# A change to a kernel

A Trainium2 kernel in Tile. Each change is traced through the code before it is run; then its result is given, and at the end why.

## The inputs

From the reference program:

~~~python
D_MODEL = 2048
BATCH = 1
SEQ = 256
DEPTH = 2
N_HEADS = 32
N_KV_HEADS = 4
HEAD_DIM = D_MODEL // N_HEADS
GROUP = N_HEADS // N_KV_HEADS
Q_DIM = N_HEADS * HEAD_DIM
KV_DIM = N_KV_HEADS * HEAD_DIM
D_FF = 4 * D_MODEL
WINDOW = 128
MOBA_BLOCK = 256
MOBA_TOPK = 3
MOBA_Q_CHUNK = 16
N_A_LAYERS = (DEPTH + 1) // 2
N_B_LAYERS = DEPTH - N_A_LAYERS
RMS_EPS = 1e-6
NEG_INF = -1e30
kernel_name = "yoco_swa_sink_moba_hybrid"
_drawn_inputs = setup_inputs
def setup_inputs(seed: int = 0) -> dict:
    key = jax.random.key(seed)
    ks = jax.random.split(key, 16)
    f32 = jnp.float32
    def w(k, shape, fan_in):
        return jax.random.normal(k, shape, f32) * (fan_in ** -0.5)
    def gain(k, shape):
        return 1.0 + 0.05 * jax.random.normal(k, shape, f32)
    return {
        "x": jax.random.normal(ks[0], (BATCH, SEQ, D_MODEL), f32),
        "w_qkv_a": w(ks[1], (N_A_LAYERS, D_MODEL, Q_DIM + 2 * KV_DIM), D_MODEL),
        "sinks_a": 0.5 * jax.random.normal(ks[2], (N_A_LAYERS, N_HEADS), f32),
        "w_o_a": w(ks[3], (N_A_LAYERS, Q_DIM, D_MODEL), Q_DIM),
        "kv_norm": gain(ks[4], (D_MODEL,)),
        "w_kv_shared": w(ks[5], (D_MODEL, 2 * KV_DIM), D_MODEL),
        "w_q_b": w(ks[6], (N_B_LAYERS, D_MODEL, Q_DIM), D_MODEL),
        "w_o_b": w(ks[7], (N_B_LAYERS, Q_DIM, D_MODEL), Q_DIM),
        "norm_attn_pre": gain(ks[8], (DEPTH, D_MODEL)),
        "norm_attn_post": gain(ks[9], (DEPTH, D_MODEL)),
        "norm_mlp_pre": gain(ks[10], (DEPTH, D_MODEL)),
        "norm_mlp_post": gain(ks[11], (DEPTH, D_MODEL)),
        "w_up": w(ks[12], (DEPTH, D_MODEL, D_FF), D_MODEL),
        "w_down": w(ks[13], (DEPTH, D_FF, D_MODEL), D_FF),
    }
def setup_inputs(seed=0):
    import zlib
    import numpy as np
    out = dict(_drawn_inputs(seed))
    spreads = {}
    factors = {}
    for name, (base, spread) in spreads.items():
        noise = np.random.default_rng([zlib.crc32(name.encode()), seed]).standard_normal(out[name].shape)
        drawn = base * np.exp(spread * noise) if base else spread * noise
        out[name] = __import__('jax').numpy.asarray(drawn.astype(out[name].dtype))
    for name, factor in factors.items():
        out[name] = (out[name] * factor).astype(out[name].dtype)
    return out
~~~

## The kernel

This version passes the check below. Lines that stand in the diff are not repeated here, as marked.

~~~python
from contextlib import ExitStack
import numpy as np
import concourse.bass as bass
import concourse.tile as tile
from concourse import mybir
from concourse.masks import make_identity
from concourse._compat import with_exitstack
F32 = mybir.dt.float32
F32R = mybir.dt.float32r
BF16 = mybir.dt.bfloat16
AF = mybir.ActivationFunctionType
ALU = mybir.AluOpType
AX = mybir.AxisListType
P = 128
T = 256
NH = 2
D = 2048
KT = D // P
H = 32
HKV = 4
G = H // HKV
HD = 64
KVD = HKV * HD
FF = 8192
# ... lines 25 to 33 stand in the diff
    nc = tc.nc
    pool = ctx.enter_context(tc.tile_pool(name="pool", bufs=1))
    psum = ctx.enter_context(tc.tile_pool(name="psum", bufs=4, space=bass.MemoryType.PSUM))
    def bank(tag, name):
        return psum.tile([P, 512], F32, tag=tag, name=name)
# ... lines 39 to 46 stand in the diff
    make_identity(nc, ident)
    eps = pool.tile([P, 1], F32, name="eps")
    nc.vector.memset(eps, EPS)
    graw = pool.tile([5 * KT, P], F32, name="graw")
    gsrc = [n_attn_pre[0], n_mlp_pre[0], kv_norm, n_attn_pre[1], n_mlp_pre[1]]
    for i, g in enumerate(gsrc):
        nc.scalar.dma_start(graw[i * KT:(i + 1) * KT], g.rearrange("(k p) -> k p", p=P))
    gcol = pool.tile([P, 5 * KT], F32, name="gcol")
    gps = bank("b", "gps")
    nc.tensor.transpose(gps[:, :5 * KT], graw, ident[:5 * KT, :5 * KT])
    nc.vector.tensor_copy(gcol, gps[:, :5 * KT])
    near = pool.tile([P, T], F32, name="near")
    full = pool.tile([P, T], F32, name="full")
    nc.gpsimd.iota(full, pattern=[[1, T]], base=-P, channel_multiplier=-1,
                   allow_small_or_imprecise_dtypes=True)
    nc.gpsimd.affine_select(out=full, in_=full, pattern=[[-1, T]], compare_op=ALU.is_ge, fill=MASKED,
                            base=P, channel_multiplier=1)
    nc.gpsimd.affine_select(out=near, in_=full, pattern=[[1, T]], compare_op=ALU.is_ge, fill=MASKED,
# ... lines 65 to 87 stand in the diff
        nc.vector.scalar_tensor_tensor(s[:, 4:5], s[:, 2:3], s[:, 2:3], s[:, 3:4], op0=ALU.mult, op1=ALU.mult)
        nc.vector.tensor_scalar(s[:, 4:5], s[:, 4:5], -0.5, 1.5, op0=ALU.mult, op1=ALU.add)
# ... lines 90 to 137 stand in the diff
        t = tiles[k // 4][:, k % 4]
        return t[:, hf * P:(hf + 1) * P], t[:, T + hf * P:T + (hf + 1) * P]
    def mm_tok(ps, xh, xl, wh, wl, first, last):
# ... lines 141 to 148 stand in the diff
                mm_tok(acc[hf], *halves(xT, k, hf), hl[0][:, j], hl[1][:, j], k == 0, k == KT - 1)
# ... lines 150 to 175 stand in the diff
        for g in range(HKV):
            a = slice((g % 2) * HD, (g % 2) * HD + HD)
            b = slice(HD - (g % 2) * HD, P - (g % 2) * HD)
            src = pk[a, (g // 2) * T:(g // 2 + 1) * T]
            nc.scalar.activation(ks[a, g, 0], src, AF.Copy)
            nc.scalar.activation(ks[b, g, 0], src, AF.Copy)
# ... lines 182 to 191 stand in the diff
                for f in range(4):
                    o = acc[f // 2][:, (f % 2) * T:(f % 2 + 1) * T]
                    fs = slice(f * P, (f + 1) * P)
                    nc.tensor.matmul(o, hi[:, j, fs], t[:, :T], start=(k == 0 and f % 2 == 0), stop=False,
                                     skip_group_check=True)
# ... lines 197 to 206 stand in the diff
                nc.scalar.activation(q[a, e], src[a], AF.Copy, scale=0.125)
                nc.vector.scalar_tensor_tensor(q[b, e], src[a], 0.125, q[a, e].bitcast(F32),
# ... lines 209 to 313 stand in the diff
                nc.tensor.transpose(pt[:, j * P:(j + 1) * P], h[:, j * P:(j + 1) * P], ident)
            pt4 = pt.rearrange("p (j t) -> p j t", t=P)
# ... lines 316 to 325 stand in the diff
                    k = 2 * i + j
                    t = xT[k // 4][:, k % 4]
                    nc.tensor.matmul(acc[f], hi[:, j, fs], t, start=(k == 0), stop=False, skip_group_check=True)
                    nc.tensor.matmul(acc[f][:, :T], lo[:, j, fs], t[:, :T], start=False, stop=(k == KT - 1),
                                     skip_group_check=True)
        for f in range(4):
            s = pool.tile([P, T], F32, tag="kb", bufs=4, name="us")
# ... lines 333 to 409 stand in the diff
def kernel(**inputs):
    import concourse.bacc as _bacc
    from concourse.bass_utils import run_bass_kernel_spmd as _run
    nc = _bacc.Bacc("TRN2", target_bir_lowering=False, num_devices=1)
    arrays, args = {}, []
    for name in _INS:
        a = np.ascontiguousarray(inputs[name])
        arrays[f"in_{name}_dram"] = a
        args.append(nc.dram_tensor(f"in_{name}_dram", a.shape, mybir.dt.from_np(a.dtype), kind="ExternalInput").ap())
    for i, (shape, dtype) in enumerate(_OUTS):
        dt = mybir.dt.from_np(np.dtype(dtype))
        args.append(nc.dram_tensor(f"out_{i}_dram", shape, dt, kind="ExternalOutput").ap())
    with tile.TileContext(nc) as tc:
        trunk(tc, *args)
    r = _run(nc, [arrays], core_ids=[0])
    return r.results[0]["out_0_dram"]
~~~

## The check

Each version is built for the chip and then run in the instruction-level simulator with its race detector on. The run must end, and the outputs must be finite and agree with the reference within bounds. A version can fail by a data race, a semaphore race, a deadlock, NaN or inf, wrong values, a read of memory that it has not written, or a refusal by the build. The simulator fills memory that was never written with NaN and refuses most reads of bytes that still belong to an earlier tile. Tile gives a tile its slot at its first write; tiles of one tag take their slots in the order in which the code first writes them, while other ready work may be reordered; a deadlock over slots is found when the kernel is built.

## Change 1, to the kernel above

~~~diff
--- before.py
+++ after.py
@@ -25,9 +25,15 @@
 FB = 2048
 EPS = 1e-6
 STAG = 5
-WBUFS = 6
+HBUFS = 7
+RBUFS = 9
+QBUFS = 6
+BBUFS = 3
+POOL_NORM = 2
+SCORES = (2, 5)
+TURNS = ((9, 10), (13, 16))
 SLOPES = [float(s) for s in np.exp2(-8.0 * np.arange(1, H + 1, dtype=np.float32) / H).astype(np.float32)]
-MASKED = -1e33
+MASKED = -1e32
 @with_exitstack
 def trunk(ctx: ExitStack, tc: tile.TileContext, x, w_qkv_a, sinks_a, w_o_a, kv_norm, w_kv_shared,
           w_q_b, w_o_b, n_attn_pre, n_attn_post, n_mlp_pre, n_mlp_post, w_up, w_down, out):
@@ -39,8 +45,8 @@
     xs = []
     for hf in range(NH):
         t = pool.tile([P, D], F32, tag="res", bufs=2, name=f"x{hf}")
-        for c in range(2):
-            cs = slice(c * 1024, (c + 1) * 1024)
+        for c in range(4):
+            cs = slice(c * 512, (c + 1) * 512)
             nc.sync.dma_start(t[:, cs], x[0, hf * P:(hf + 1) * P, cs])
         xs.append(t)
     ident = pool.tile([P, P], F32, name="ident")
@@ -65,23 +71,27 @@
                             base=-1, channel_multiplier=-1)
     sink = pool.tile([P, H], F32, name="sink")
     nc.scalar.dma_start(sink, bass.AP(tensor=sinks_a.tensor, offset=sinks_a.offset, ap=[[0, P], [1, H]]))
-    nsink = pool.tile([P, H], F32, name="nsink")
-    nc.vector.tensor_scalar(nsink, sink, -1.0, None, op0=ALU.mult)
-    nsplit = [0]
-    def weights(src, shape):
-        raw = pool.tile([P, *shape], F32, tag="raw", bufs=3, name="raw")
-        hi = pool.tile([P, *shape], F32R, tag="hi", bufs=WBUFS, name="hi")
-        lo = pool.tile([P, *shape], F32R, tag="lo", bufs=WBUFS, name="lo")
+    def weights(src, shape, gain=None):
+        lo = pool.tile([P, *shape], F32R, tag="lo", bufs=RBUFS, name="lo")
+        hi = pool.tile([P, *shape], F32R, tag="hi", bufs=HBUFS, name="hi")
+        raw = lo.bitcast(F32)
         nc.sync.dma_start(raw, src)
-        nc.scalar.activation(hi, raw, AF.Copy)
-        nc.vector.tensor_sub(lo, raw, hi.bitcast(F32))
-        nsplit[0] += 1
+        if gain is None:
+            nc.scalar.activation(hi, raw, AF.Copy)
+            nc.vector.tensor_sub(lo, raw, hi.bitcast(F32))
+        else:
+            for i in range(shape[0]):
+                c = gain[0] * KT + gain[1] + i
+                g = gcol[:, c:c + 1]
+                nc.scalar.activation(hi[:, i], raw[:, i], AF.Copy, scale=g)
+                nc.vector.scalar_tensor_tensor(lo[:, i], raw[:, i], g, hi[:, i].bitcast(F32),
+                                               op0=ALU.mult, op1=ALU.subtract)
         return hi, lo
     def rows(w, k0, nk, c0, nc_):
         return w[k0 * P:(k0 + nk) * P, c0:c0 + nc_].rearrange("(k p) n -> p k n", p=P)
-    def rstd_of(parts, n):
-        s = pool.tile([P, 6], F32, tag="stat", bufs=8, name="stat")
-        nc.vector.reduce_sum(s[:, 0:1], parts[:, :n], axis=AX.X)
+    def rstd_of(parts):
+        s = pool.tile([P, 6], F32, tag="stat", bufs=12, name="stat")
+        nc.vector.reduce_sum(s[:, 0:1], parts, axis=AX.X)
         nc.scalar.activation(s[:, 1:2], s[:, 0:1], AF.Ln, bias=eps, scale=1.0 / D)
         nc.scalar.activation(s[:, 2:3], s[:, 1:2], AF.Exp, scale=-0.5)
         nc.vector.tensor_scalar(s[:, 3:4], s[:, 0:1], 1.0 / D, EPS, op0=ALU.mult, op1=ALU.add)
@@ -90,48 +100,34 @@
         nc.vector.tensor_mul(s[:, 5:6], s[:, 2:3], s[:, 4:5])
         return s[:, 5:6]
     def square_sum(acc, src):
-        junk = pool.tile([P, 1024], BF16, tag="junk", bufs=1, name="junk")
-        nc.scalar.activation(junk[:, :src.shape[-1]], src, AF.Square, accum_out=acc)
+        junk = pool.tile([P, 512], BF16, tag="junk", bufs=2, name="junk")
+        nc.scalar.activation(junk, src, AF.Square, accum_out=acc)
     def parts_tile():
-        return pool.tile([P, 4], F32, tag="parts", bufs=6, name="parts")
-    def post_norm(hf, src, gain):
+        return pool.tile([P, 4], F32, tag="parts", bufs=8, name="parts")
+    def x_rstd(hf):
         a = parts_tile()
-        for c in range(2):
-            square_sum(a[:, c:c + 1], src[:, c * 1024:(c + 1) * 1024])
-        r = rstd_of(a, 2)
-        b = parts_tile()
+        for c in range(4):
+            square_sum(a[:, c:c + 1], xs[hf][:, c * 512:(c + 1) * 512])
+        return rstd_of(a)
+    def add_normed(hf, ug, parts, each):
+        r = rstd_of(parts)
         for c in range(4):
             cs = slice(c * 512, (c + 1) * 512)
-            nc.vector.scalar_tensor_tensor(src[:, cs], src[:, cs], r, gain[:, cs], op0=ALU.mult, op1=ALU.mult)
-            nc.gpsimd.tensor_add(xs[hf][:, cs], xs[hf][:, cs], src[:, cs])
-            square_sum(b[:, c:c + 1], xs[hf][:, cs])
-        return b, 4
-    def x_parts(hf):
-        a = parts_tile()
-        for c in range(2):
-            square_sum(a[:, c:c + 1], xs[hf][:, c * 1024:(c + 1) * 1024])
-        return a, 2
-    def scaled(hf, parts):
-        r = rstd_of(*parts)
-        t = pool.tile([P, D], F32, tag="acc", bufs=2, name="scaled")
-        for c in range(4):
-            cs = slice(c * 512, (c + 1) * 512)
-            nc.vector.tensor_scalar(t[:, cs], xs[hf][:, cs], r, None, op0=ALU.mult)
-        return t
-    def to_T(hf, t, dsts, ps_tag):
-        for q in range(4):
-            pt = bank(ps_tag, f"pt{q}")
+            nc.vector.scalar_tensor_tensor(xs[hf][:, cs], ug[:, cs], r, xs[hf][:, cs], op0=ALU.mult, op1=ALU.add)
+            each(hf, c)
+    def to_T(dst, name):
+        def each(hf, c):
+            if not dst:
+                dst.extend(act_tiles("x", name))
+            pt = bank("b", f"pt{c}")
             for j in range(4):
-                k = 4 * q + j
-                nc.tensor.transpose(pt[:, j * P:(j + 1) * P], t[:, k * P:(k + 1) * P], ident)
-            for tiles, gi in dsts:
-                for j in range(4):
-                    g = gcol[:, gi * KT + 4 * q + j:gi * KT + 4 * q + j + 1]
-                    hi = tiles[q][:, j, hf * P:(hf + 1) * P]
-                    lo = tiles[q][:, j, T + hf * P:T + (hf + 1) * P]
-                    nc.scalar.activation(hi, pt[:, j * P:(j + 1) * P], AF.Copy, scale=g)
-                    nc.vector.scalar_tensor_tensor(lo, pt[:, j * P:(j + 1) * P], g, hi.bitcast(F32),
-                                                   op0=ALU.mult, op1=ALU.subtract)
+                k = 4 * c + j
+                nc.tensor.transpose(pt[:, j * P:(j + 1) * P], xs[hf][:, k * P:(k + 1) * P], ident)
+            pt4 = pt.rearrange("p (j t) -> p j t", t=P)
+            hi = dst[c][:, :, hf * P:(hf + 1) * P]
+            nc.scalar.activation(hi, pt4, AF.Copy)
+            nc.vector.tensor_sub(dst[c][:, :, T + hf * P:T + (hf + 1) * P], pt4, hi.bitcast(F32))
+        return each
     def act_tiles(tag, name):
         return [pool.tile([P, 4, 2 * T], F32R, tag=tag, bufs=4, name=f"{name}{i}") for i in range(4)]
     def halves(tiles, k, hf):
@@ -141,8 +137,8 @@
         nc.tensor.matmul(ps, xh, wh, start=first, stop=False)
         nc.tensor.matmul(ps, xh, wl, start=False, stop=False)
         nc.tensor.matmul(ps, xl, wh, start=False, stop=last)
-    def kv_proj(xT, w, c0, tags):
-        acc = [bank(tags[hf], f"kv{hf}") for hf in range(NH)]
+    def head_proj(xT, w, c0, gi):
+        acc = [bank("a", f"kv{hf}") for hf in range(NH)]
         def step(hf, i, hl):
             for j in range(2):
                 k = 2 * i + j
@@ -150,26 +146,27 @@
         n = KT // 2
         head = []
         for i in range(min(STAG, n)):
-            head.append(weights(rows(w, 2 * i, 2, c0, 512), (2, 512)))
+            head.append(weights(rows(w, 2 * i, 2, c0, 512), (2, 512), (gi, 2 * i)))
             step(0, i, head[i])
         for i, hl in enumerate(head):
             step(1, i, hl)
         for i in range(STAG, n):
-            hl = weights(rows(w, 2 * i, 2, c0, 512), (2, 512))
+            hl = weights(rows(w, 2 * i, 2, c0, 512), (2, 512), (gi, 2 * i))
             for hf in range(NH):
                 step(hf, i, hl)
         return acc
-    def kv_evac(acc):
+    def kv_evac(acc, r):
         ks = pool.tile([P, HKV, 2, T], F32R, tag="k", bufs=1, name="ks")
         vs = []
         pk = bank("b", "pk")
         for hf in range(NH):
             kt = pool.tile([P, KVD], F32, tag="kb", bufs=4, name="ktok")
-            nc.scalar.activation(kt, acc[hf][:, :KVD], AF.Copy)
+            nc.scalar.activation(kt, acc[hf][:, :KVD], AF.Copy, scale=r[hf])
             v = pool.tile([P, HKV, 2, HD], F32R, tag="v", bufs=2, name="vs")
             src = acc[hf][:, KVD:].rearrange("p (g d) -> p g d", d=HD)
-            nc.scalar.activation(v[:, :, 0, :], src, AF.Copy)
-            nc.vector.tensor_sub(v[:, :, 1, :], src, v[:, :, 0, :].bitcast(F32))
+            nc.scalar.activation(v[:, :, 0, :], src, AF.Copy, scale=r[hf])
+            nc.vector.scalar_tensor_tensor(v[:, :, 1, :], src, r[hf], v[:, :, 0, :].bitcast(F32),
+                                           op0=ALU.mult, op1=ALU.subtract)
             vs.append(v)
             for j in range(2):
                 nc.tensor.transpose(pk[:, j * T + hf * P:j * T + (hf + 1) * P], kt[:, j * P:(j + 1) * P], ident)
@@ -182,10 +179,10 @@
             nc.vector.tensor_sub(ks[a, g, 1], src, ks[a, g, 0].bitcast(F32))
             nc.vector.tensor_sub(ks[b, g, 1], src, ks[a, g, 0].bitcast(F32))
         return ks, vs
-    def q_proj(xT, w, g):
+    def q_proj(xT, w, g, gi):
         acc = [bank("a", f"q{i}") for i in range(2)]
         for i in range(KT // 2):
-            hi, lo = weights(rows(w, 2 * i, 2, g * 512, 512), (2, 512))
+            hi, lo = weights(rows(w, 2 * i, 2, g * 512, 512), (2, 512), (gi, 2 * i))
             for j in range(2):
                 k = 2 * i + j
                 t = xT[k // 4][:, k % 4]
@@ -197,10 +194,11 @@
                     nc.tensor.matmul(o, hi[:, j, fs], t[:, T:], start=False, stop=False, skip_group_check=True)
                     nc.tensor.matmul(o, lo[:, j, fs], t[:, :T], start=False, stop=(k == KT - 1),
                                      skip_group_check=True)
+                rounds(1)
         qs = []
         for f in range(4):
             src = acc[f // 2][:, (f % 2) * T:(f % 2 + 1) * T]
-            q = pool.tile([P, 2, T], F32R, tag="q", bufs=4, name=f"qs{f}")
+            q = pool.tile([P, 2, T], F32R, tag="q", bufs=QBUFS, name=f"qs{f}")
             for e in range(2):
                 a = slice(e * HD, e * HD + HD)
                 b = slice(HD - e * HD, P - e * HD)
@@ -209,105 +207,169 @@
                                                op0=ALU.mult, op1=ALU.subtract)
             qs.append(q)
         return qs
-    def attention(g, qs, ks, vs, oT, dist, with_sink):
-        for qb in range(2):
+    agenda, clock = [], [0]
+    def plan(after, fn):
+        agenda.append((clock[0] + after, len(agenda), fn))
+    def rounds(n):
+        for _ in range(n):
+            clock[0] += 1
+            due = sorted(e for e in agenda if e[0] <= clock[0])
+            for e in due:
+                agenda.remove(e)
+                e[2]()
+    def attention(g, qs, ks, vs, oT, dist, with_sink, r, std):
+        def scores(qb, hp):
             nk = P * (qb + 1)
-            k0 = T - nk
-            pr = pool.tile([P, G, T], F32, tag="acc", bufs=2, name="pr")
-            for hp in range(G // 2):
-                ps = bank("b", "sc")
-                for e in range(2):
-                    h = 2 * hp + e
-                    o = ps[:, e * T:(e + 1) * T]
-                    lhs = qs[hp][:, e, qb * P:(qb + 1) * P]
-                    nc.tensor.matmul(o, lhs, ks[:, g, 0], start=True, stop=False)
-                    nc.tensor.matmul(o, lhs, ks[:, g, 1], start=False, stop=True)
-                    nc.vector.scalar_tensor_tensor(pr[:, h, :nk], dist[:, k0:], SLOPES[g * G + h], o[:, :nk],
-                                                   op0=ALU.mult, op1=ALU.add)
-            st = pool.tile([P, 4, G], F32, tag="st", bufs=4, name="st")
-            nmax, ssum, es, rs = (st[:, i] for i in range(4))
-            nc.vector.reduce_max(nmax, pr[:, :, :nk], axis=AX.X, negate=True)
+            if hp == 0:
+                pr[qb] = pool.tile([P, G, T], F32, tag="acc", bufs=2, name="pr")
+                st[qb] = pool.tile([P, 5, G], F32, tag="st", bufs=4, name="st")
+            ps = bank("b", "sc")
+            for e in range(2):
+                h = 2 * hp + e
+                gh = g * G + h
+                o = ps[:, e * T:(e + 1) * T]
+                lhs = qs[hp][:, e, qb * P:(qb + 1) * P]
+                bias = pool.tile([P, T], F32, tag="bias", bufs=BBUFS, name="bias")
+                nc.gpsimd.tensor_scalar(bias[:, :nk], dist[:, T - nk:], std[qb], SLOPES[gh], op0=ALU.mult, op1=ALU.mult)
+                nc.tensor.matmul(o, lhs, ks[:, g, 0], start=True, stop=False)
+                nc.tensor.matmul(o, lhs, ks[:, g, 1], start=False, stop=True)
+                nc.vector.tensor_tensor_reduce(pr[qb][:, h, :nk], o[:, :nk], bias[:, :nk], r[qb],
+                                               sink[:, gh:gh + 1] if with_sink else MASKED,
+                                               ALU.add, ALU.max, st[qb][:, 0, h:h + 1])
+        def softmax(qb):
+            nk = P * (qb + 1)
+            mx, nmax, ssum, es, rs = (st[qb][:, i] for i in range(5))
+            nc.vector.tensor_scalar(nmax, mx, -1.0, None, op0=ALU.mult)
             if with_sink:
-                hs = slice(g * G, (g + 1) * G)
-                nc.vector.tensor_tensor(nmax, nmax, nsink[:, hs], op=ALU.min)
-                nc.vector.tensor_add(es, nmax, sink[:, hs])
+                nc.vector.tensor_sub(es, sink[:, g * G:(g + 1) * G], mx)
                 nc.scalar.activation(es, es, AF.Exp)
             for h in range(G):
-                nc.scalar.activation(pr[:, h, :nk], pr[:, h, :nk], AF.Exp, bias=nmax[:, h:h + 1],
-                                     accum_out=ssum[:, h:h + 1])
+                p = pr[qb][:, h, :nk]
+                nc.scalar.activation(p, p, AF.Exp, bias=nmax[:, h:h + 1], accum_out=ssum[:, h:h + 1])
             if with_sink:
                 nc.vector.tensor_add(ssum, ssum, es)
             nc.vector.reciprocal(rs, ssum)
             for h in range(G):
-                nc.vector.tensor_scalar(pr[:, h, :nk], pr[:, h, :nk], rs[:, h:h + 1], None, op0=ALU.mult)
+                p = pr[qb][:, h, :nk]
+                eng = nc.gpsimd if h % 4 < POOL_NORM else nc.vector
+                eng.tensor_scalar(p, p, rs[:, h:h + 1], None, op0=ALU.mult)
+        def turn(qb, b, kb):
+            pt = bank("b", "pT")
+            for j in range(4):
+                nc.tensor.transpose(pt[:, j * P:(j + 1) * P], pr[qb][:, 4 * b + j, kb * P:(kb + 1) * P], ident)
+            ph = pool.tile([P, 512], F32R, tag="pT", bufs=4, name="ph")
+            pl = pool.tile([P, 512], F32R, tag="pT", bufs=4, name="pl")
+            nc.scalar.activation(ph, pt, AF.Copy)
+            nc.vector.tensor_sub(pl, pt, ph.bitcast(F32))
+            pT[qb, b, kb] = ph, pl
+        def mix(qb, b):
+            po = bank("b", "po")
+            for kb in range(qb + 1):
+                ph, pl = pT.pop((qb, b, kb))
+                v = vs[kb][:, g].rearrange("p a d -> p (a d)")
+                nc.tensor.matmul(po, v, ph, start=(kb == 0), stop=False)
+                nc.tensor.matmul(po, v, pl, start=False, stop=(kb == qb))
+            po4 = po.rearrange("p (a e t) -> p a e t", e=2, t=P)
+            tmp = pool.tile([P, 2, P], F32, tag="kb", bufs=4, name="otmp")
+            o = pool.tile([P, 2, P], F32, tag="kb", bufs=4, name="ofull")
+            for e in range(2):
+                a = slice(e * HD, e * HD + HD)
+                c = slice(HD - e * HD, P - e * HD)
+                nc.scalar.activation(tmp[a], po4[c, :, e], AF.Copy)
+                nc.vector.tensor_add(o[a], po4[a, :, e], tmp[a])
+            hi = oT[g][:, 2 * b:2 * b + 2, qb * P:(qb + 1) * P]
+            lo = oT[g][:, 2 * b:2 * b + 2, T + qb * P:T + (qb + 1) * P]
+            nc.scalar.activation(hi, o, AF.Copy)
+            nc.vector.tensor_sub(lo, o, hi.bitcast(F32))
+        pr, st, pT = {}, {}, {}
+        for qb in range(2):
+            for hp in range(G // 2):
+                plan(SCORES[qb] + hp, lambda qb=qb, hp=hp: scores(qb, hp))
+            plan(SCORES[qb] + G // 2, lambda qb=qb: softmax(qb))
             for b in range(2):
-                po = bank("b", "po")
                 for kb in range(qb + 1):
-                    pt = bank("b", "pT")
-                    for j in range(4):
-                        nc.tensor.transpose(pt[:, j * P:(j + 1) * P], pr[:, 4 * b + j, kb * P:(kb + 1) * P], ident)
-                    ph = pool.tile([P, 512], F32R, tag="pT", bufs=4, name="ph")
-                    pl = pool.tile([P, 512], F32R, tag="pT", bufs=4, name="pl")
-                    nc.scalar.activation(ph, pt, AF.Copy)
-                    nc.vector.tensor_sub(pl, pt, ph.bitcast(F32))
-                    v = vs[kb][:, g].rearrange("p a d -> p (a d)")
-                    nc.tensor.matmul(po, v, ph, start=(kb == 0), stop=False)
-                    nc.tensor.matmul(po, v, pl, start=False, stop=(kb == qb))
-                po4 = po.rearrange("p (a e t) -> p a e t", e=2, t=P)
-                tmp = pool.tile([P, 2, P], F32, tag="kb", bufs=4, name="otmp")
-                o = pool.tile([P, 2, P], F32, tag="kb", bufs=4, name="ofull")
-                for e in range(2):
-                    a = slice(e * HD, e * HD + HD)
-                    c = slice(HD - e * HD, P - e * HD)
-                    nc.scalar.activation(tmp[a], po4[c, :, e], AF.Copy)
-                    nc.vector.tensor_add(o[a], po4[a, :, e], tmp[a])
-                hi = oT[g][:, 2 * b:2 * b + 2, qb * P:(qb + 1) * P]
-                lo = oT[g][:, 2 * b:2 * b + 2, T + qb * P:T + (qb + 1) * P]
-                nc.scalar.activation(hi, o, AF.Copy)
-                nc.vector.tensor_sub(lo, o, hi.bitcast(F32))
-    def o_proj(oT, w, acc):
-        for p in range(2):
-            ps = [[bank("a", f"o{hf}{c}") for c in range(2)] for hf in range(NH)]
-            def step(hf, k, hl):
-                for c in range(2):
-                    cs = slice(c * 512, (c + 1) * 512)
-                    mm_tok(ps[hf][c], *halves(oT, k, hf), hl[0][:, cs], hl[1][:, cs], k == 0, k == KT - 1)
-            def evac(hf):
-                for c in range(2):
-                    c0 = p * 1024 + c * 512
-                    nc.scalar.activation(acc[hf][:, c0:c0 + 512], ps[hf][c], AF.Copy)
-            ahead = STAG if p else 1
-            tail = []
-            for k in range(KT):
-                hl = weights(w[k * P:(k + 1) * P, p * 1024:(p + 1) * 1024], (1024,))
-                if k < KT - ahead:
-                    for hf in range(NH):
-                        step(hf, k, hl)
-                else:
-                    step(0, k, hl)
-                    tail.append((k, hl))
-            evac(0)
-            for k, hl in tail:
+                    plan(TURNS[qb][b] + kb, lambda qb=qb, b=b, kb=kb: turn(qb, b, kb))
+                plan(TURNS[qb][b] + qb + 2, lambda qb=qb, b=b: mix(qb, b))
+    def col_pass(xT, w, r0, p, tag, ahead, evac, between=None):
+        ps = [[bank(tag, f"o{hf}{c}") for c in range(2)] for hf in range(NH)]
+        def step(hf, k, hl):
+            for c in range(2):
+                cs = slice(c * 512, (c + 1) * 512)
+                mm_tok(ps[hf][c], *halves(xT, k, hf), hl[0][:, cs], hl[1][:, cs], k == 0, k == KT - 1)
+        tail = []
+        for k in range(KT):
+            r = r0 + k * P
+            hl = weights(w[r:r + P, p * 1024:(p + 1) * 1024], (1024,))
+            step(0, k, hl)
+            rounds(1)
+            if k < KT - ahead:
                 step(1, k, hl)
-            evac(1)
-    def mlp(xT, wu, wd, acc):
-        for fb in range(FF // FB):
+                rounds(1)
+            else:
+                tail.append((k, hl))
+        for c in range(2):
+            evac(0, 2 * p + c, ps[0][c])
+        if between:
+            between()
+        for k, hl in tail:
+            step(1, k, hl)
+        for c in range(2):
+            evac(1, 2 * p + c, ps[1][c])
+    def o_proj(oT, w, gain, each):
+        grow = gain_row(gain)
+        ug = accumulators("ug")
+        parts = [parts_tile() for _ in range(NH)]
+        def evac(hf, c, ps):
+            cs = slice(c * 512, (c + 1) * 512)
+            square_sum(parts[hf][:, c:c + 1], ps)
+            nc.vector.tensor_mul(ug[hf][:, cs], ps, grow[:, cs])
+        col_pass(oT, w, 0, 0, "a", 1, evac)
+        col_pass(oT, w, 0, 1, "a", STAG, evac, lambda: add_normed(0, ug[0], parts[0], each))
+        add_normed(1, ug[1], parts[1], each)
+    def mlp(xT, wu, wd, gi, gain, r_of, each):
+        grow = gain_row(gain)
+        acc = accumulators("mlp")
+        parts = [parts_tile() for _ in range(NH)]
+        r = rb = None
+        nb = FF // FB
+        for fb in range(nb):
             hT = act_tiles("o", f"h{fb}")
             for j in range(4):
                 c0 = fb * FB + j * 512
                 if fb == 0 and j == 0:
-                    up_tok(xT, wu, c0, hT[j])
+                    u = head_proj(xT, wu, c0, gi)
+                    r = [r_of(hf) for hf in range(NH)]
+                    rb = over_partitions(r)
+                    up_tok(u, r, hT[j])
                 else:
-                    up_feat(xT, wu, c0, hT[j], "b" if j % 2 == 0 else "a")
-            down(hT, wd, fb, acc)
-    def split_h(h, hi, lo):
-        nc.scalar.activation(hi, h, AF.Copy)
-        nc.vector.tensor_sub(lo, h, hi.bitcast(F32))
-    def up_tok(xT, w, c0, hT):
-        acc = kv_proj(xT, w, c0, "aa")
+                    up_feat(xT, wu, c0, gi, rb, hT[j], "b" if j % 2 == 0 else "a")
+            def evac(hf, c, ps, fb=fb):
+                a = acc[hf][:, c * 512:(c + 1) * 512]
+                if fb == 0:
+                    nc.scalar.activation(a, ps, AF.Copy)
+                else:
+                    nc.vector.tensor_add(a, ps, a)
+                if fb == nb - 1:
+                    square_sum(parts[hf][:, c:c + 1], a)
+                    nc.gpsimd.tensor_mul(a, a, grow[:, c * 512:(c + 1) * 512])
+            last = fb == nb - 1
+            col_pass(hT, wd, fb * FB, 0, "b", 1, evac)
+            col_pass(hT, wd, fb * FB, 1, "a", STAG if last else 1, evac,
+                     (lambda: add_normed(0, acc[0], parts[0], each)) if last else None)
+        add_normed(1, acc[1], parts[1], each)
+    def over_partitions(r):
+        pr = bank("b", "rbp")
+        for hf in range(NH):
+            w = pool.tile([P, P], F32, tag="rw", bufs=2, name="rw")
+            nc.vector.tensor_copy(w, r[hf].to_broadcast([P, P]))
+            nc.tensor.transpose(pr[:, hf * P:(hf + 1) * P], w, ident)
+        rb = pool.tile([P, T], F32, tag="rb", bufs=1, name="rb")
+        nc.vector.tensor_copy(rb, pr[:, :T])
+        return rb
+    def up_tok(acc, r, hT):
         for hf in range(NH):
             h = pool.tile([P, 512], F32, tag="pT", bufs=4, name="htok")
-            nc.scalar.activation(h, acc[hf], AF.Relu)
+            nc.scalar.activation(h, acc[hf], AF.Relu, scale=r[hf])
             nc.vector.tensor_mul(h, h, h)
             pt = bank("b", "hpt")
             for j in range(4):
@@ -316,10 +378,10 @@
             hi = hT[:, :, hf * P:(hf + 1) * P]
             nc.scalar.activation(hi, pt4, AF.Copy)
             nc.vector.tensor_sub(hT[:, :, T + hf * P:T + (hf + 1) * P], pt4, hi.bitcast(F32))
-    def up_feat(xT, w, c0, hT, tag):
+    def up_feat(xT, w, c0, gi, rb, hT, tag):
         acc = [bank(tag, f"u{f}") for f in range(4)]
         for i in range(KT // 2):
-            hi, lo = weights(rows(w, 2 * i, 2, c0, 512), (2, 512))
+            hi, lo = weights(rows(w, 2 * i, 2, c0, 512), (2, 512), (gi, 2 * i))
             for f in range(4):
                 fs = slice(f * P, (f + 1) * P)
                 for j in range(2):
@@ -333,77 +395,42 @@
             h = pool.tile([P, T], F32, tag="kb", bufs=4, name="uh")
             nc.scalar.activation(s, acc[f][:, T:], AF.Copy)
             nc.vector.tensor_add(s, acc[f][:, :T], s)
-            nc.vector.scalar_tensor_tensor(h, s, 0.0, s, op0=ALU.max, op1=ALU.mult)
-            split_h(h, hT[:, f, :T], hT[:, f, T:])
-    def down(hT, w, fb, acc):
-        last = fb == FF // FB - 1
-        ps = [[bank("ab"[hf], f"d{hf}{c}") for c in range(4)] for hf in range(NH)]
-        def step(hf, i, hl):
-            k, p = divmod(i, 2)
-            for c in range(2):
-                cs = slice(c * 512, (c + 1) * 512)
-                mm_tok(ps[hf][2 * p + c], *halves(hT, k, hf), hl[0][:, cs], hl[1][:, cs], k == 0, k == KT - 1)
-        def evac(hf):
-            for c in range(4):
-                a = acc[hf][:, c * 512:(c + 1) * 512]
-                if fb == 0:
-                    nc.scalar.activation(a, ps[hf][c], AF.Copy)
-                else:
-                    nc.vector.tensor_add(a, ps[hf][c], a)
-        n = 2 * KT
-        ahead = STAG if last else 2
-        tail = []
-        for i in range(n):
-            k, p = divmod(i, 2)
-            r = fb * KT + k
-            hl = weights(w[r * P:(r + 1) * P, p * 1024:(p + 1) * 1024], (1024,))
-            if i < n - ahead:
-                for hf in range(NH):
-                    step(hf, i, hl)
-            else:
-                step(0, i, hl)
-                tail.append((i, hl))
-        evac(0)
-        for i, hl in tail:
-            step(1, i, hl)
-        evac(1)
+            nc.gpsimd.scalar_tensor_tensor(h, s, 0.0, rb, op0=ALU.max, op1=ALU.mult)
+            nc.vector.tensor_mul(h, h, h)
+            nc.scalar.activation(hT[:, f, :T], h, AF.Copy)
+            nc.vector.tensor_sub(hT[:, f, T:], h, hT[:, f, :T].bitcast(F32))
     def gain_row(g):
-        t = pool.tile([P, D], F32, tag="grow", bufs=1, name="grow")
+        t = pool.tile([P, D], F32, tag="k", bufs=1, name="grow")
         nc.scalar.dma_start(t, bass.AP(tensor=g.tensor, offset=g.offset, ap=[[0, P], [1, D]]))
         return t
     def accumulators(name):
         return [pool.tile([P, D], F32, tag="acc", bufs=2, name=f"{name}{hf}") for hf in range(NH)]
-    xT = act_tiles("x", "xa")
+    def store(hf, c):
+        cs = slice(c * 512, (c + 1) * 512)
+        nc.sync.dma_start(out[0, hf * P:(hf + 1) * P, cs], xs[hf][:, cs])
+    xT = []
     for hf in range(NH):
-        to_T(hf, scaled(hf, x_parts(hf)), [(xT, 0)], "ab"[hf])
-    q_w, q_x, q_sink, q_dist = w_qkv_a[0], xT, True, near
-    kv = kv_proj(xT, w_qkv_a[0], D, "ab")
-    for layer in range(2):
-        ks, vs = kv_evac(kv)
+        for c in range(4):
+            to_T(xT, "xa0")(hf, c)
+    layers = [(w_qkv_a[0], D, 0, w_qkv_a[0], 0, True, near, w_o_a[0]),
+              (w_kv_shared, 0, 2, w_q_b[0], 3, False, full, w_o_b[0])]
+    for layer, (w_kv, c_kv, g_kv, w_q, g_q, with_sink, dist, w_o) in enumerate(layers):
+        kv = head_proj(xT, w_kv, c_kv, g_kv)
+        r = [x_rstd(hf) for hf in range(NH)]
+        std = []
+        for hf in range(NH):
+            s = pool.tile([P, 1], F32, tag="std", bufs=2, name="std")
+            nc.vector.reciprocal(s, r[hf])
+            std.append(s)
+        ks, vs = kv_evac(kv, r)
         oT = act_tiles("o", f"o{layer}")
         for g in range(HKV):
-            attention(g, q_proj(q_x, q_w, g), ks, vs, oT, q_dist, q_sink)
-        grow = gain_row(n_attn_post[layer])
-        acc = accumulators(f"mix{layer}")
-        o_proj(oT, (w_o_a, w_o_b)[layer][0], acc)
-        xT = act_tiles("x", f"xm{layer}")
-        for hf in range(NH):
-            to_T(hf, scaled(hf, post_norm(hf, acc[hf], grow)), [(xT, 1 + 3 * layer)], "b")
-        grow = gain_row(n_mlp_post[layer])
-        acc = accumulators(f"mlp{layer}")
-        mlp(xT, w_up[layer], w_down[layer], acc)
-        if layer == 0:
-            xkv = act_tiles("o", "xkv")
-            q_x = act_tiles("x", "xq")
-            for hf in range(NH):
-                t = scaled(hf, post_norm(hf, acc[hf], grow))
-                to_T(hf, t, [(xkv, 2), (q_x, 3)], "ab"[hf])
-            q_w, q_sink, q_dist = w_q_b[0], False, full
-            kv = kv_proj(xkv, w_kv_shared, 0, "ab")
-        else:
-            for hf in range(NH):
-                post_norm(hf, acc[hf], grow)
-                nc.sync.dma_start(out[0, hf * P:(hf + 1) * P, :], xs[hf])
+            attention(g, q_proj(xT, w_q, g, g_q), ks, vs, oT, dist, with_sink, r, std)
+        xT = []
+        o_proj(oT, w_o, n_attn_post[layer], to_T(xT, f"xm{layer}"))
+        xm, xT = xT, []
+        mlp(xm, w_up[layer], w_down[layer], 1 + 3 * layer, n_mlp_post[layer], x_rstd,
+            to_T(xT, "xa1") if layer == 0 else store)
 _INS = ["x", "w_qkv_a", "sinks_a", "w_o_a", "kv_norm", "w_kv_shared", "w_q_b", "w_o_b", "norm_attn_pre",
         "norm_attn_post", "norm_mlp_pre", "norm_mlp_post", "w_up", "w_down"]
 _OUTS = [((1, T, D), "float32")]
~~~

### Trace

1. The diff in order.
   - Constants: `WBUFS` becomes `HBUFS = 7` and `RBUFS = 9`; `QBUFS`, `BBUFS`, `POOL_NORM`, `SCORES`, `TURNS` are new; `MASKED` becomes -1e32.
   - `x` loads in four pieces; `nsink` goes.
   - `weights`: the DMA lands in a bitcast of `lo`; a norm gain may be folded in.
   - `rstd_of`, `square_sum`, `x_rstd`, `add_normed`, `to_T`: normalisation is deferred, and the raw `xs` is transposed.
   - `head_proj`, `kv_evac`, `q_proj`: take `gi` and `r`.
   - `attention`: work is deferred through `plan`/`rounds`; a reduce with running max is used.
   - `col_pass`, `o_proj`, `mlp`: two column passes on tags "a" and "b".
   - `over_partitions`, `up_feat`: `r` is spread as a row.
   - `gain_row` moves to tag "k"; the main loop is rewritten.

2. `weights`. `nc.sync.dma_start(raw, src)` writes the bytes of `lo`, `hi` is made from `raw`, then `tensor_sub(lo, raw, ...)` rewrites them in place. Could `lo` be overwritten before `hi` reads it? The subtraction reads `hi`, so it follows the activation. Input and output start at the same address and step alike, so no partial overlap arises. With a gain, `c = gain[0] * KT + gain[1] + i`: for `gi` 3 and `2*i` = 14 the columns are 62 and 63, inside 80. `gcol[p, k]` holds the gain of row k·128+p, which is the row in that partition. This closes.

3. Live weights. `head_proj` holds STAG = 5 pairs, and `col_pass` with `ahead = STAG` holds 5, against 7 `hi` and 9 `lo`. Both fit.

4. Space, in bytes per partition, with small tiles rounded to 32: res 16384, ident 512, eps 32, graw 512, gcol 320, near and full 2048, sink 128, lo 36864, hi 28672, stat 384, junk 2048, parts 256, x 32768, o 32768, k 8192, kb 4096, v 4096, pT 8192, q 12288, bias 3072, acc 16384, st 640, rw 1024, rb 1024, std 64. The sum is 212768. The Trainium skill's SBUF page gives about 208 KiB usable, that is 212992. It fits with little to spare; any unseen scratch in `make_identity` does not show here.

5. `rounds` sorts the tuples `(time, len(agenda), fn)` that `plan` appends. Could two agree in both numbers and compare functions? Within one call the length only grows. The first call makes indices 0 to 19. `q_proj` runs 16 rounds (`rounds(1)` is inside `for j`). Left over are the turn at +17 (index 18) and the mix at +19 (index 19). The next call starts at index 2; its entries at +18 and +19 carry 2 and 3. No tie appears, and later calls only shift the indices by two.

6. Order inside one group: scores of block 0 at 2–5, softmax 6, turns at 9 and 10, mixes 11 and 12. Block 1 has scores 5–8, softmax 9, turns 13, 14, mix 16, turns 16, 17, mix 19. Tag "pT" has four slots: the turns at 9 and 10 fill them and are consumed by 12; 13 and 14 fill them again. At 16 the mix has the smaller index, so it precedes the turn. The next group's turns come at 25. `pr` of the next group is first written at 18 and 21, after the old blocks' last reads at 10 and 17. This holds.

7. After group 3, are `oT` tiles written before `o_proj` reads them? The first pass makes two rounds per k up to k = 14. Group 2's remainder runs at rounds 1 and 3, before k = 8. Group 3's last mix is at round 19, during k = 9; `oT[3]` is first read at k = 12, after 24 rounds. Writes precede reads, and the agenda is empty by the pass's end.

8. `grow` has tag "k" with one buffer, and `o_proj` issues its DMA while group 3's scores still have to read `ks`. Can this deadlock? The slot goes to `grow` only after every access to `ks`, including those emitted later. Those scores need `qs`, `bias`, `pr`, a "b" bank; none waits on `grow`, whose first reader is `evac(0)` after k = 15. Other ready work may pass the waiting DMA, so no cycle exists. The MLP's `grow` waits for the last `evac(1)` of `o_proj`, earlier in the code, and the next `ks` follows that MLP.

9. The reduce computes `(o + bias) * r` with `bias = dist * std * slope` and `std = 1/r`, so `o*r + dist*slope`; the keys already carry their own `r`, and q is raw times 0.125. The running max starts at the sink or at -1e32. Masked scores are at least 1e32·0.0039 ≈ 4e29 below zero, finite, and exp gives 0. `nmax = -mx` feeds the exponent and `es = exp(sink - mx)` joins the sum. One input is PSUM and one SBUF, with pointer scalars apart, as the PSUM page allows on VectorE. The acceptance of a pointer `scale` depends on an unprinted builder.

10. Operands of the printed GpSimd calls: `bias`, `dist`, `std`, `pr`, `rs`, `h`, `s`, `rb`, `a`, `grow`, `near` and `full` are all in SBUF, so its ban on PSUM is met. `s` in `up_feat` is copied out first.

11. Banks. `head_proj` takes two "a" banks and `q_proj` two; `col_pass` four. In `o_proj` the deferred attention and `to_T` use "b", leaving the four "a" banks alone. In the MLP, `up_feat` j = 3 uses "a", pass 0 "b", pass 1 "a" with transposes in "b". No holder waits on a later one.

12. Values. `add_normed` squares `ps` before the gain and adds `ug * r` into `xs`. In the last feed-forward block, `square_sum` reads `a` before the GpSimd multiply; Tile orders that overwrite. `relu(s)·rb` squared matches `Relu(scale=r)` squared. `over_partitions` transposes a broadcast column, giving `r[token]` along the row in every partition. `x_rstd` reads `xs` before `add_normed` changes it, and twelve `stat` slots outlast `r`.

13. Tag "x": `xT` is last read in group 3's projection, `xm` in the last `up_feat`; the new tiles are first written in `between()` of the second column pass that follows. The list is filled before `mlp` or the next layer reads it.

14. No fault follows from the printed lines. The riskiest access is the `grow` DMA into the slot `ks` still holds; it closes because the pending scores need nothing from `grow` and its first reader comes after them. Residual doubt lies in the narrow margin and the new operand forms. The forecast is a pass.

Verdict before the run: it passes the check (chance of passing: 74 in 100).

### Result

The version was refused by the build.

~~~text
ValueError: I-3496: Engine Pool is invalid for TensorScalarPtr instruction. Must be DVE. A scalar_tensor_tensor runs only on the Vector engine (DVE), and the compiler refuses the program. Use nc.vector.scalar_tensor_tensor
  line 450, in kernel: trunk(tc, *args)
  line 432, in trunk: mlp(xm, w_up[layer], w_down[layer], 1 + 3 * layer, n_mlp_post[layer], x_rstd,
  line 345, in mlp: up_feat(xT, wu, c0, gi, rb, hT[j], "b" if j % 2 == 0 else "a")
  line 398, in up_feat: nc.gpsimd.scalar_tensor_tensor(h, s, 0.0, rb, op0=ALU.max, op1=ALU.mult)
~~~

## Trying a fix

The build refuses a `TensorScalarPtr` instruction on engine Pool: a `scalar_tensor_tensor` is accepted only on the Vector engine. The call at line 398, in `up_feat`, reached from `mlp`, computes `h` as the larger of `s` and 0.0, times `rb`. Change 1 set it off: the old line used `nc.vector` with `s` as second tensor, and the new one takes `rb` and also moves to `nc.gpsimd`. Step 10 checked only that the operands lie in SBUF, not whether Pool accepts the operation. A repair has to keep the ReLU and the factor `rb` and issue them on an accepted engine. Naming `nc.vector` does this in one instruction. The other printed `scalar_tensor_tensor` calls already use `nc.vector`; the Pool calls left are `iota`, `affine_select`, `tensor_scalar` and `tensor_mul`.

~~~diff
--- before.py
+++ after.py
@@ -396,5 +396,5 @@
             nc.scalar.activation(s, acc[f][:, T:], AF.Copy)
             nc.vector.tensor_add(s, acc[f][:, :T], s)
-            nc.gpsimd.scalar_tensor_tensor(h, s, 0.0, rb, op0=ALU.max, op1=ALU.mult)
+            nc.vector.scalar_tensor_tensor(h, s, 0.0, rb, op0=ALU.max, op1=ALU.mult)
             nc.vector.tensor_mul(h, h, h)
             nc.scalar.activation(hT[:, f, :T], h, AF.Copy)
~~~

The same operands and operations are issued on the required engine, and both tensors start at partition 0 in SBUF. No tile or byte is added, so the slot counts and the 212768-byte total stay. `attention` was traced before `mlp`, so its Pool `tensor_scalar` and its reduce got past their builders. Still unseen are the later `gpsimd.tensor_mul`, the narrow margin and the deferred order around `grow`. A pass is the likelier outcome. Chance of passing: 76 in 100.

The patched version was refused by the build.

~~~text
DOES NOT COMPILE: [INTERNAL_ERROR] [NCC_INLA001] Unhandled exception with message: === BIR verification failed ===
Reason: Instruction output is consumed by FP32r matmult I-169 but is not rounded to FP32r
Instruction: I-163
Opcode: DMACopy
Instruction Source: (DMACopy: I-163)Source Kernel "kernel:"File "kernel.py",line 78
Output index: 0
Argument AP:
Access Pattern: [[1024,128],[512,2],[1,512]]
Offset: 0
Memory Location: {lo_161}@SB<0,69216>(128x4096)#Internal DebugInfo: <lo_161||[128, 2, 512]>
[cut]
~~~

### A second try, on top of the first

The first cause was right: the Pool refusal is gone, and a fault that it hid now shows. DMACopy I-163, at line 78, writes `lo_161`, a [128, 2, 512] tile, and FP32r matmul I-169 consumes that location. Line 78 is likely `nc.sync.dma_start(raw, src)`. Change 1 made `raw` a bitcast of `lo`, so the DMA puts unrounded F32 there. The later Vector write into `lo` does not satisfy the verifier. Step 2 checked only order and overlap. One repair is to land the DMA in an F32 tile that no matmul reads; rounding `raw` itself would lose the low part. The 7 `hi` and 9 `lo` slots fill 65536 bytes. Four `raw`, six `hi` and six `lo` fill the same, and cover the 5 held pairs.

~~~diff
--- before.py
+++ after.py
@@ -26,6 +26,6 @@
 EPS = 1e-6
 STAG = 5
-HBUFS = 7
-RBUFS = 9
+HBUFS = 6
+RBUFS = 4
 QBUFS = 6
 BBUFS = 3
@@ -73,7 +73,7 @@
     nc.scalar.dma_start(sink, bass.AP(tensor=sinks_a.tensor, offset=sinks_a.offset, ap=[[0, P], [1, H]]))
     def weights(src, shape, gain=None):
-        lo = pool.tile([P, *shape], F32R, tag="lo", bufs=RBUFS, name="lo")
+        lo = pool.tile([P, *shape], F32R, tag="lo", bufs=HBUFS, name="lo")
         hi = pool.tile([P, *shape], F32R, tag="hi", bufs=HBUFS, name="hi")
-        raw = lo.bitcast(F32)
+        raw = pool.tile([P, *shape], F32, tag="raw", bufs=RBUFS, name="raw")
         nc.sync.dma_start(raw, src)
         if gain is None:
~~~

Only the activation and the Vector subtraction read `raw`, and every write into `lo` is now an F32R output of a compute instruction. The 16 weight slots keep the total at 212768 bytes. Six pairs hold the 5 kept back by STAG, as in the kernel before the change. The `grow` DMA shares a slot with `ks` but is a separate F32 tile. Another verifier rule or a fault in the run may still be hidden. Chance of passing: 77 in 100.

The patched version passed the check.

The pass confirms both faults and shows that the space total fits; the patched version was not run on a chip. The patch cures both for the check. It gives up Pool for the ReLU product, the DMA into `lo`'s bytes, one `hi` slot and three `lo` slots. "Step 2 checked only order and overlap" is false: it also recounted the `gcol` columns.

## Why change 1 failed

Two rules of the build decide the case, and both come from its messages. An instruction has to exist on the engine that it names, wherever its operands lie. And when a DMA from a kernel input writes a tile that an FP32r matmul consumes, it has to round to FP32r; one that lands F32 bytes there is refused, even though a rounding write follows it.

Before the change, `nc.vector` on the ReLU line met the first rule. A separate F32 tile of tag "raw" met the second: the DMA wrote only that, and `lo` was written only by `nc.vector.tensor_sub`.

A pointer scalar on Pool is not what was refused: the passing version keeps `nc.gpsimd.tensor_scalar` with `std[qb]` and with `rs[:, h:h + 1]`.

On a chip. The build refuses this version, so no program exists and nothing reaches a chip.

The trace in hindsight. Step 10's statement is true, but not enough: it never asked whether Pool accepts each instruction. The printed code gave a hint, not a proof: every other `scalar_tensor_tensor`, in `weights`, `rstd_of`, `add_normed`, `kv_evac` and `q_proj`, is on `nc.vector`, and this line was moved off it. Step 12 checked only that line's arithmetic, and step 14 left a vague doubt about "new operand forms". Step 14's forecast of a pass was wrong, and so was its choice of the `grow` DMA as the riskiest access: the patched version keeps that DMA and passes.

Step 2's "This closes" came too early. Its order of reads and writes holds, but it never asked which instructions write the tile that the matmul takes. The bitcast in `raw = lo.bitcast(F32)` was the place to ask.

Step 12 also names the wrong function, without effect on the outcome: `ps` is squared in `evac` of `o_proj`, not in `add_normed`.

Steps 4, 5 and 6 hold on recounting: 212768 bytes, twenty plan entries and the round numbers. The patched version keeps that byte total and passes, so the narrow margin was enough. It also keeps the reduce with its pointer `scale`, which answers step 9's doubt.

To carry over. When a change moves an instruction from `nc.vector` to `nc.gpsimd`, check that the instruction itself is allowed on Pool, apart from where its operands lie; `scalar_tensor_tensor` is refused there, while `tensor_scalar` with a pointer scalar and `tensor_mul` were accepted. When a change lets a DMA from a kernel input land in a tile that an FP32r matmul reads, check every writer of that tile, not only the last: the unrounded DMA is refused even if a rounded write follows.
